# A change to a kernel

A Trainium2 kernel in Tile for eight cores. Each change is traced through the code before it is run; then its result is given, and at the end why.

## The inputs

From the reference program:

~~~python
D_MODEL = 1024
BATCH = 1
SEQ = 128
DEPTH = 2
DEC_BATCH = 1
DEC_SEQ = 512
PAST_LEN = 128
GRID_W = 64
HEAD_DIM = 64
NA_HEADS = 8
NA_WIDTH = NA_HEADS * HEAD_DIM
FNET_GROUPS = 4
FNET_GROUP_DIM = 128
FNET_WIDTH = FNET_GROUPS * FNET_GROUP_DIM
WIN_ROWS = 8
WIN_COLS = 16
D_FF = 2816
N_SUB = 3
N_MOD = 3 * N_SUB
IN_WIDTH = 3 * NA_WIDTH + FNET_WIDTH + 2 * D_MODEL
Q_BLOCK = 128
ATTN_SCALE = HEAD_DIM ** -0.5
ALPHA = (2 * DEPTH) ** 0.25
BETA = (8 * DEPTH) ** -0.25
LN_EPS = 1e-5
NEG_INF = -1e30
kernel_name = 'hybrid_fnet_natten_macaron_deepnorm_step'
_drawn_inputs = setup_float32
def setup_float32(seed: int = 0) -> dict:
    key = jax.random.key(0)
    ks = jax.random.split(key, 20)
    nrm = lambda k_, shape, s: jax.random.normal(k_, shape, jnp.float32) * s
    return {
        'x_prompt': nrm(ks[0], (BATCH, SEQ, D_MODEL), 1.0),
        'x_sample': nrm(ks[1], (DEC_BATCH, DEC_SEQ, D_MODEL), 1.0),
        'cache_k': nrm(ks[2], (DEC_BATCH, DEPTH, NA_HEADS, PAST_LEN, HEAD_DIM), 1.0),
        'cache_v': nrm(ks[3], (DEC_BATCH, DEPTH, NA_HEADS, PAST_LEN, HEAD_DIM), 1.0),
        'c': nrm(ks[4], (DEC_BATCH, D_MODEL), 1.0),
        'c_ctx': nrm(ks[5], (D_MODEL,), 1.0),
        'w_ada': nrm(ks[6], (DEPTH, D_MODEL, N_MOD * D_MODEL), 0.5 * D_MODEL ** -0.5),
        'b_ada': nrm(ks[7], (DEPTH, N_MOD * D_MODEL), 0.01),
        'ln_g': 1.0 + nrm(ks[8], (DEPTH, N_SUB, D_MODEL), 0.01),
        'ln_b': nrm(ks[9], (DEPTH, N_SUB, D_MODEL), 0.01),
        'w_ff1_up': nrm(ks[10], (DEPTH, D_MODEL, 2 * D_FF), D_MODEL ** -0.5),
        'w_ff1_down': nrm(ks[11], (DEPTH, D_FF, D_MODEL), BETA * D_FF ** -0.5),
        'w_in': nrm(ks[12], (DEPTH, D_MODEL, IN_WIDTH), D_MODEL ** -0.5),
        'rpb': nrm(ks[13], (DEPTH, NA_HEADS, 2 * WIN_ROWS - 1, 2 * WIN_COLS - 1), 0.02),
        'w_fourier': nrm(ks[14], (DEPTH, FNET_WIDTH, D_MODEL), BETA * FNET_WIDTH ** -0.5),
        'w_na_out': nrm(ks[15], (DEPTH, NA_WIDTH, D_MODEL), BETA * NA_WIDTH ** -0.5),
        'w_out': nrm(ks[16], (DEPTH, D_MODEL, D_MODEL), BETA * D_MODEL ** -0.5),
        'w_ff2_up': nrm(ks[17], (DEPTH, D_MODEL, 2 * D_FF), D_MODEL ** -0.5),
        'w_ff2_down': nrm(ks[18], (DEPTH, D_FF, D_MODEL), BETA * D_FF ** -0.5),
    }
def setup_float32(seed=0):
    import zlib
    import numpy as np
    out = dict(_drawn_inputs(seed))
    spreads = {}
    factors = {'cache_k': 8.0, 'cache_v': 8.0, 'b_ada': 4.264, 'rpb': 8.0, 'w_na_out': 3.68}
    for name, (base, spread) in spreads.items():
        noise = np.random.default_rng([zlib.crc32(name.encode()), seed]).standard_normal(out[name].shape)
        drawn = base * np.exp(spread * noise) if base else spread * noise
        out[name] = __import__('jax').numpy.asarray(drawn.astype(out[name].dtype))
    for name, factor in factors.items():
        out[name] = (out[name] * factor).astype(out[name].dtype)
    return out
def setup_inputs():
    return {k: jnp.asarray(v).astype(jnp.bfloat16) for k, v in setup_float32(0).items()}
~~~

## The kernel

This version passes the check below. Parts that the changes do not touch are left out, as marked.

~~~python
import numpy as np
import ml_dtypes
import concourse.bass as bass
from concourse import mybir
BF = mybir.dt.bfloat16
F32 = mybir.dt.float32
I32 = mybir.dt.int32
ALU = mybir.AluOpType
AF = mybir.ActivationFunctionType
AX_X = mybir.AxisListType.X
DEPTH, D, KC = 2, 1024, 8
FF, FFC = 2816, 352
FT = [(0, 128), (128, 256), (256, 352)]
TOK = 80
CHUNKS = [(0, 40), (40, 80)]
T = 40
N = 8 * T
# ... lines 18 to 24 stand in the diff
def input_shard_spec():
    return {
        "x_prompt": (None, ALL, None),
        "x_sample": (None, ALL, None),
# ... lines 29 to 34 left out
def _consts():
    bf = ml_dtypes.bfloat16
# ... lines 37 to 40 left out
    c128, s128 = np.cos(a) / np.sqrt(128), np.sin(a) / np.sqrt(128)
    cs = np.zeros((8, 128, 128))
    for r in range(8):
        h = (r % 2) * 64
        cs[r, :, :64] = c128[:, h:h + 64]
        cs[r, :, 64:] = s128[:, h:h + 64]
    c["csmix"] = cs.astype(bf)
# ... lines 48 to 62 stand in the diff
            q = 16 * jq + cl
            c0 = min(max(q - 8, 0), 48)
# ... lines 65 to 71 stand in the diff
    cn = {k: nc.inline_tensor(v, name="k_" + k) for k, v in _consts().items()}
    from contextlib import ExitStack
    with ExitStack() as es:
        E = lambda **kw: es.enter_context(tc.sbuf_pool(**kw))
        cp = E(name="cp", bufs=1)
# ... lines 77 to 80 left out
        sq = E(name="sq", bufs=1)
        ps_mm = es.enter_context(tc.psum_pool(name="psmm", bufs=5))
        ps_tr = es.enter_context(tc.psum_pool(name="pstr", bufs=2))
        ps_st = es.enter_context(tc.psum_pool(name="psst", bufs=1))
        def mm_tile():
            return ps_mm.tile([128, 512], F32, name="mm")
        def tr_tile():
            return ps_tr.tile([128, 1024], BF, name="tr")
# ... lines 89 to 94 left out
        def load(out, in_):
            d = nc.sync.dma_start(out=out, in_=in_)
            if gate_ins[0] is not None:
                tc.add_manual_dep(d.ins, gate_ins[0].ins.name, SYNC, reason="prefetch pacing")
        todo = []
        def pump(us, inst=None):
            if inst is not None:
                gate(inst)
            while todo and us > 0:
                cost, fn = todo.pop(0)
                us -= cost
                fn()
        ident = cp.tile([128, 128], BF, name="ident")
        ones = cp.tile([128, 128], BF, name="ones")
# ... lines 109 to 115 stand in the diff
        nc.scalar.dma_start(out=crow[0:8, :], in_=ins["c_ctx"][:].rearrange("(k p) -> k p", p=128))
        nc.scalar.dma_start(out=crow[8:16, :], in_=ins["c"][0].rearrange("(k p) -> k p", p=128))
        nc.vector.memset(ones[:], 1.0 / D)
        nc.vector.memset(qscale[0:64, :], 0.125)
        nc.vector.memset(qscale[64:128, :], 1.0)
        eps = cp.tile([128, 1], F32, name="eps")
        junk = cp.tile([128, 1], F32, name="junk")
        nc.vector.memset(eps[:], 1e-5)
        def act_set(fn):
            nc.scalar.activation(junk[:], eps[:], fn)
        HALF = (slice(0, 4), slice(4, 8))
        w_ada = ins["w_ada"]
        def load_ada(l, base, per, c0, c1, q):
            t = wa.tile([128, KC, 384], BF, name="ada")
            def go(k0, k1):
                load(t[:, k0:k1, 0:c1 - c0], w_ada[l, 128 * k0:128 * k1, bass.ds(pid * per + (base + c0), c1 - c0)].rearrange("(k p) n -> p k n", p=128))
            for k0, k1 in ((0, 4), (4, 8)):
                q.append((1.2, lambda k0=k0, k1=k1: go(k0, k1)))
# ... lines 134 to 141 stand in the diff
        csmix = cp.tile([128, 128], BF, name="csmix")
        dftp = cp.tile([128, 2, 128], BF, name="dftp")
        dfts = cp.tile([128, 2, 4, 512], BF, name="dfts")
        def load_ff(l, which, q):
            wu, wd = ins["w_ff%d_up" % which], ins["w_ff%d_down" % which]
# ... lines 147 to 149 left out
            def up(t, base, k0, k1):
                load(t[:, k0:k1, :], wu[l, 128 * k0:128 * k1, bass.ds(pid * FFC + base, FFC)].rearrange("(k p) n -> p k n", p=128))
            def down():
                load(d[:, 0:2, :], wd[l, 0:256, :].rearrange("(t p) n -> p t n", p=128))
                load(d[0:96, 2, :], wd[l, 256:352, :])
            q += [(1.1, lambda: up(g, FF, 0, 4)), (1.1, lambda: up(g, FF, 4, 8)), (1.1, lambda: up(a, 0, 0, 4)), (1.1, lambda: up(a, 0, 4, 8)), (2.2, down)]
            return a, g, d
        ff_w = {}
        at_w = {}
# ... lines 159 to 166 stand in the diff
        wo = cp.tile([128, KC, D], BF, name="wo")
        def load_attn(l, q):
            wi = ins["w_in"]
            qv = w1.tile([128, KC, 128], BF, name="wqv")
            k = w1.tile([128, KC, 64], BF, name="wk")
            f = w1.tile([128, KC, 128], BF, name="wf")
            gg = w1.tile([128, KC, 256], BF, name="wgg")
# ... lines 174 to 180 left out
            q += [(.75, lambda: col(qv[:, :, 0:64], 0, 64)), (.75, lambda: col(qv[:, :, 64:128], 1024, 64)), (.75, lambda: col(k[:], 512, 64)),
                  (1.5, lambda: col(f[:], 1536, 128, pid // 2)), (1.6, lambda: col(gg[:], 2048, 256))]
            q += [(1.6, lambda n=n, p0=p0, c0=c0: lnf(n, p0, c0)) for n, p0 in (("w_na_out", 0), ("w_fourier", 64)) for c0 in (0, 4)]
            q += [(1.6, lambda k0=k0: lwo(k0)) for k0 in (0, 2, 4, 6)]
            return dict(qv=qv, k=k, f=f, gg=gg, nf=nf)
        M0 = cp.tile([128, 8, 3, 2], F32, name="M0")
# ... lines 187 to 201 stand in the diff
            inc = cc.remote_dma_broadcast_einops(out_ap, in_ap, remote_sem=s, **pat)
            cc.wait_inc(s, inc, acquire=[acquire])
        AG = dict(repeat="R p f -> S p R f")
        A2A = dict(rearrange="R p S f -> S p R f")
        trx = tr_tile()
# ... lines 207 to 215 stand in the diff
                i = nc.vector.tensor_copy(raw[c][:, ks], xT[:, ks, CHUNKS[c][0]:CHUNKS[c][1]])
                send_u(c, h, raw[c])
            return i
        send_raw(0)
        tr = tr_tile()
        nc.tensor.transpose(tr[:, 72:88], crow[:], ident[0:16, 0:16])
        sc = cp.tile([128, 2, KC], BF, name="sc")
        nc.scalar.activation(sc[:].rearrange("p t k -> p (t k)"), tr[:, 72:88], AF.Silu)
        def ada_mm(pieces):
            pm = mm_tile()
# ... lines 226 to 240 left out
        cols = cp.tile([128, 240], F32, name="cols")
        nc.vector.tensor_copy(cols[:, 0:72], tr[:, 0:72])
        nc.vector.tensor_scalar(cols[:, 8:16], cols[:, 8:16], 1.0, None, ALU.add)
        def late_cols():
            tr = tr_tile()
# ... lines 246 to 269 left out
        def sub_params(l, i, nxt, gate=False):
            P = {}
            if gate:
                P["gate"] = gate_cols(l, i, 0.5)
            ag = sp.tile([128, 2, KC], F32, name="agb")
            nc.vector.tensor_scalar(ag[:, 0], lng(l, i), ALPHA, None, ALU.mult)
            nc.vector.tensor_scalar(ag[:, 1], lnb(l, i), ALPHA, None, ALU.mult)
            P["ag"] = ag
            if nxt:
                nl, ni = nxt
                g2 = sp.tile([128, KC, 2], F32, name="g2s")
                b2 = sp.tile([128, KC, 2], F32, name="b2s")
                scl = modv[nl][:, 3 * ni + 1]
                nc.vector.scalar_tensor_tensor(g2[:], scl, 1.0, lng(l, i).unsqueeze(2).broadcast_to([128, KC, 2]), ALU.add, ALU.mult)
                nc.vector.scalar_tensor_tensor(b2[:], scl, 1.0, lnb(l, i).unsqueeze(2).broadcast_to([128, KC, 2]), ALU.add, ALU.mult)
                nc.vector.tensor_tensor(b2[:], b2[:], modv[nl][:, 3 * ni], ALU.add)
# ... lines 286 to 313 stand in the diff
            a, b = CHUNKS[ch]
            for k in range(KC):
                shift, scale = (modv[0][:, m, k] for m in (0, 1))
                for kind, lo, hi in parts(a, b):
                    v = U[ch][:, k // 4, :, k % 4, lo:hi]
                    if (kind if ch == 0 else k % 2) or k > 4:
                        eng = nc.vector if kind else nc.gpsimd
                        i = eng.tensor_scalar(v, v, scale[:, kind:kind + 1], shift[:, kind:kind + 1], ALU.mult, ALU.add)
                    else:
                        nc.scalar.activation(v, v, AF.Identity, scale=scale[:, kind:kind + 1], bias=shift[:, kind:kind + 1])
            return i
        entry(0)
# ... lines 326 to 332 stand in the diff
            while any(streams):
                for x in streams:
                    if x:
                        x.pop(0)()
        class Norm:
# ... lines 338 to 343 stand in the diff
                if 0 in hs:
                    self.s = sq.tile([128, KC, w], F32, name=f"s{key}")
                    self.st = sp.tile([128, KC, 2, w], BF, name=f"st{w}")
                s, st = self.s, self.st
                for h in hs:
                    ks = HALF[h]
                    self.getp(h, s, self.P, self.a, self.b)
                    nc.scalar.activation(st[:, ks, 1, :], s[:, ks], AF.Square)
                    nc.vector.tensor_copy(st[:, ks, 0, :], s[:, ks])
            def stats(self):
                w = self.w
                pst = self.pst = ps_st.tile([128, 512], F32, name="pst")
                for k in range(KC):
                    nc.tensor.matmul(pst[:, 0:2 * w], lhsT=ones[:], rhs=self.st[:, k].rearrange("p s t -> p (s t)"), start=(k == 0), stop=(k == KC - 1))
            def wide(self, ap, n=KC):
                return ap.unsqueeze(1).broadcast_to([128, n, self.w])
            def center(self, eng, ks):
                P, w, d, u, mean = self.P, self.w, self.d, self.u, self.mean
# ... lines 362 to 367 left out
            def rsq(self, *others):
                key, P, pst, w = self.key, self.P, self.pst, self.w
# ... lines 370 to 395 left out
            def carry(self):
                if self.last is not None:
                    return
                P, w = self.P, self.w
                bt = lambda ap: ap.unsqueeze(2).broadcast_to([128, KC, w])
                x2 = sq.tile([128, KC, w], F32, name="x2")
                nc.gpsimd.tensor_tensor(x2[:], self.d[:], self.wide(self.rstd[:]), ALU.mult)
                nc.gpsimd.tensor_tensor(x2[:], x2[:], bt(P["ag"][:, 0]), ALU.mult)
                nc.gpsimd.tensor_tensor(AXT[:, :, self.a:self.b], x2[:], bt(P["ag"][:, 1]), ALU.add)
            def apply(self):
                key, P, u, w = self.key, self.P, self.u, self.w
                if self.last is None:
                    us = sq.tile([128, KC, w], BF, name=f"us{key}")
                else:
                    us = self.xo = sq.tile([128, KC, w], BF, name=f"xo{w}")
                def fin(eng, ks):
                    if self.last is None:
                        by_kind(eng, self.a, self.b, us[:, ks], u[:, ks], P["b2"][:, ks], ALU.add)
                    else:
                        eng.tensor_tensor(us[:, ks], u[:, ks], lnb(*self.last)[:, ks].unsqueeze(2).broadcast_to([128, 4, w]), ALU.add)
                for eng, ks in zip((nc.vector, nc.gpsimd), HALF):
# ... lines 417 to 426 stand in the diff
                for h, eng in enumerate((nc.scalar.copy, nc.vector.tensor_copy)):
                    tro = tr_tile()
                    for k in range(4):
                        nc.tensor.transpose(tro[0:w, 128 * k:128 * k + 128], xo[:, 4 * h + k, :], ident[:])
                    self.sent = eng(xsf[p0:p0 + w, 512 * h:512 * h + 512], tro[0:w, 0:512])
                xr = XR[p0:p0 + w]
                xchg(xr, xsf[p0:p0 + w, :], xr, **AG)
                def store(after=None):
                    for kind, lo, hi in parts(self.a, self.b):
                        if kind == 0:
                            d = nc.sync.dma_start(out=outs[0][0].rearrange("(r t) d -> t r d", t=16), in_=XR[0:16, :, :])
                        else:
                            c = self.a + lo - 16
                            d = nc.sync.dma_start(out=outs[1][0].rearrange("(r c) d -> c r d", c=64)[c:c + hi - lo], in_=XR[p0 + lo:p0 + hi])
# ... lines 441 to 449 stand in the diff
                self.w, self.cols, self.pe_sum, self.loads = ff_w[l, which], cols, pe_sum, loads
                self.p = {}
                self.h = [sq.tile([128, 3, 8 * (t1 - t0)], BF, name=f"h{c}") for c, (_, t0, t1) in enumerate(cols)]
                self.yr, off = [], [0, 0]
                for i, t0, t1 in cols:
                    n = 32 * (t1 - t0)
                    self.yr.append([YR[i][:, off[i] + h * n:off[i] + h * n + n].rearrange("p (r f) -> p r f", r=8) for h in range(2)])
# ... lines 457 to 462 stand in the diff
            def up_mm(self, ch, t):
                a_w, g_w, _ = self.w
                i, t0, t1 = self.cols[ch]
                f0, f1 = FT[t]
                m, n = f1 - f0, 8 * (t1 - t0)
                self.p[ch, t] = mm_tile(), mm_tile()
                for pt, w in zip(self.p[ch, t], (g_w, a_w)):
                    for k in range(KC):
                        nc.tensor.matmul(pt[0:m, 0:n], lhsT=w[:, k, f0:f1], rhs=U[i][:, k // 4, :, k % 4, t0:t1], start=(k == 0), stop=(k == KC - 1))
            def up_ew(self, ch, t):
                m, n = FT[t][1] - FT[t][0], 8 * self.norm[ch].w
                pg, pa = self.p[ch, t]
                sg = sp.tile([128, N], F32, name="sg")
                nc.scalar.activation(sg[0:m, 0:n], pg[0:m, 0:n], AF.Silu)
                def one():
                    i = nc.vector.tensor_tensor(self.h[ch][0:m, t, :], sg[0:m, 0:n], pa[0:m, 0:n], ALU.mult)
                    if t < 2 and ch < 2:
                        pump(self.loads[ch][t], i)
                return [one]
            def down(self, ch, n0, n1):
# ... lines 483 to 492 left out
                for n in range(n0, n1):
                    src = pys[n - n0][:, 0:8 * w].rearrange("p (r t) -> p r t", t=w)
# ... lines 495 to 502 left out
            def reduce(self, ch, h, s, P, a, b):
                yr, n = self.yr[ch][h], 4 * self.norm[ch].w
                if ch in self.pe_sum:
                    py = mm_tile()
# ... lines 507 to 518 left out
        def ffn_head(f, prev=None, late=None):
# ... lines 520 to 529 left out
            else:
                weave(f.up_ew(0, 0))
            f.up(0, 1)
            if prev:
                prev.stats()
                prev.rsq()
# ... lines 536 to 542 stand in the diff
            P = None if mid else params()
            if mid:
                mid()
            p = f.norm[0]
            f.up_mm(1, 0)
            p.gather(P, hs=(0,))
            weave(f.up_ew(1, 0))
            p.gather(hs=(1,))
            f.up_mm(1, 1)
            if not P:
                P = params()
                p.P = P
            p.stats()
            p.rsq(f.up_ew(1, 1))
# ... lines 557 to 569 stand in the diff
                self.l, self.W = l, at_w[l]
                self.qv = w1.tile([128, 640], BF, name="qv")
                self.kT = w1.tile([64, 640], BF, name="kT")
                self.fT = w1.tile([128, 640], BF, name="fT")
                self.oys = [sq.tile([128, 8, T], BF, name=f"oys{c}") for c in range(2)]
                self.gs = [sq.tile([128, 8, 2, T], BF, name=f"gs{c}") for c in range(2)]
                self.norm = [Norm(c, *CHUNKS[c], lambda *z, c=c: self.residual(c, *z)) for c in range(2)]
                self.pw = [[], []]
# ... lines 578 to 607 stand in the diff
                l, qv, kT = self.l, self.qv, self.kT
                tr = tr_tile()
                nc.tensor.transpose(tr[:, 0:64], qv[64:128, 0:128], ident[64:128, 64:128])
                trk = tr_tile()
                nc.tensor.transpose(trk[:, 0:64], kT[:, 0:128], ident[0:64, 0:64])
                kv = self.kv = sp.tile([128, 2, 64], BF, name="kv")
                nc.vector.tensor_copy(kv[:, 1], tr[:, 0:64])
                nc.vector.tensor_copy(kv[:, 0], trk[:, 0:64])
                xchg(KVR[l][:], kv[:].rearrange("p a b -> p (a b)"), KVR[l][:], **AG)
            def kv_out(self):
# ... lines 618 to 631 stand in the diff
                if j < 0:
                    nk = 128
                    nc.tensor.matmul(pS[:, 0:128], lhsT=qv[0:64, 0:128], rhs=kT[:, 0:128], start=True, stop=True)
                else:
# ... lines 636 to 642 stand in the diff
                pS, nk = self.S[j]
                nm = sq.tile([128, 1], F32, name=f"nm{j}")
                nc.vector.tensor_reduce(nm[:], pS[:, 0:nk], AX_X, ALU.max, negate=True)
                pr = sq.tile([128, 384], BF, name=f"pr{j}")
                sm = sq.tile([128, 1], F32, name=f"sm{j}")
                nc.scalar.activation(pr[:, 0:nk], pS[:, 0:nk], AF.Exp, bias=nm[:], accum_out=sm[:])
                self.S[j] = pr, sm, nk
            def soft_b(self, j):
                pr, sm, nk = self.S[j]
                ri = sq.tile([128, 1], F32, name=f"ri{j}")
                nc.vector.reciprocal(ri[:], sm[:])
                pump(1.1 if j > 1 else 0, nc.vector.tensor_scalar(pr[:, 0:nk], pr[:, 0:nk], ri[:], None, ALU.mult))
                self.S[j] = pr, nk
            def value(self, j):
                l = self.l
                pr, nk = self.S[j]
                tr = tr_tile()
                for t in range(nk // 128):
                    nc.tensor.transpose(tr[:, 128 * t:128 * t + 128], pr[:, 128 * t:128 * t + 128], ident[:])
                pT = sp.tile([128, 384], BF, name="pT")
                nc.vector.tensor_copy(pT[:, 0:nk], tr[:, 0:nk])
                self.S[j] = pT, nk
            def pv(self, j):
# ... lines 666 to 680 left out
                else:
                    c0 = 16 * j - 24
                    nc.scalar.copy(oys[1][0:64, :, c0:c0 + 16], o3)
            def mix_prompt(self):
                pm2 = mm_tile()
                fm = self.fmp = sq.tile([128, 128], BF, name="fmp")
                nc.tensor.matmul(pm2[:, 0:128], lhsT=self.fT[:, 0:128], rhs=csmix[:], start=True, stop=True)
                nc.vector.tensor_copy(fm[:], pm2[:, 0:128])
            def dft_prompt(self):
                py2 = mm_tile()
# ... lines 691 to 704 stand in the diff
                    for s in range(2):
                        nc.tensor.matmul(py[64:128, 0:n], lhsT=fm[:, t, 64 * s:64 * s + 64],
                                         rhs=dfts[:, s, t, :].rearrange("p (r c) -> p r c", c=64)[:, :, c0:c1],
                                         start=(t == 0 and s == 0), stop=(t == 3 and s == 1))
                p3 = py[64:128, 0:n].rearrange("p (r c) -> p r c", c=c1 - c0)
                nc.vector.tensor_copy(self.oys[ch][64:128, :, T - (c1 - c0):T], p3)
            def send_o(self, ch):
                xchg(OR[ch][:], self.oys[ch][:], OR[ch][:], **A2A)
            def branches(self, ch):
# ... lines 714 to 716 left out
                view = lambda pt: pt[:, 0:4 * T].rearrange("p (k t) -> p k t", k=4)
                for h, ks in enumerate(HALF):
                    pb, pa = mm_tile(), mm_tile()
# ... lines 720 to 738 left out
            def residual(self, ch, h, s, P, a, b):
                ks = HALF[h]
                by_kind(nc.vector, a, b, s[:, ks], self.pw[ch][h], P["gate"][:, ks], ALU.mult)
                nc.vector.tensor_tensor(s[:, ks], s[:, ks], AXT[:, ks, a:b], ALU.add)
        def attn_main(A, prev, params):
            A.qkvf(0, "qv")
# ... lines 745 to 795 stand in the diff
            A.gate_ew(1, 0)
            A.soft_b(2)
            A.soft_b(3)
            A.gate_ew(1, 1)
            act_set(AF.Sqrt)
            A.out(0)
# ... lines 802 to 807 stand in the diff
            n0.stats()
            A.pv(2)
            A.pv(3)
            A.send_o(1)
            n0.rsq()
            n0.apply()
# ... lines 814 to 818 left out
        def ffn_last(f, params, prev, late):
# ... lines 820 to 823 left out
            P = params()
# ... lines 825 to 829 left out
            n[0].stats()
            f.up_mm(2, 0)
            n[0].rsq(f.up_ew(2, 0))
            f.up(2, 1)
            n[0].apply()
            f.up(2, 2)
# ... lines 836 to 844 stand in the diff
            n[2].gather(P)
            store1 = n[1].flush()
            n[2].stats()
            n[2].rsq()
            n[2].apply()
# ... lines 850 to 864 stand in the diff
        todo += wo_late
# ... lines 866 to 879 stand in the diff
        f = FFN(0, 2)
        def mods2():
            ada_send(*ada_mm(ada2), M2, "2")
        def params2():
            fin_mods(1, 0, 9, M2)
# ... lines 885 to 894 stand in the diff
~~~

## The check

Each version is built for the chip and then run in the instruction-level simulator with its race detector on. The run must end, and the outputs must be finite and agree with the reference within bounds. A version can fail by a data race, a semaphore race, a deadlock, NaN or inf, wrong values, a read of memory that it has not written, or a refusal by the build. The simulator fills memory that was never written with NaN and refuses most reads of bytes that still belong to an earlier tile. Tile gives a tile its slot at its first write; tiles of one tag take their slots in the order in which the code first writes them, while other ready work may be reordered; a deadlock over slots is found when the kernel is built.

## Change 1, to the kernel above

~~~diff
--- before.py
+++ after.py
@@ -18,7 +18,8 @@
 ALPHA = (2 * DEPTH) ** 0.25
 WS = [0, 8, 24, 32]
 JT = [0, 1, 1, 2]
-OFFS = [15, 7, -1]
+OFFS = [0, -8, -16]
+PAD, RW = 16, 272
 NEG = -1e30
 ALL = ("core_a", "core_b", "hbm")
 GROUPS = [list(range(8))]
@@ -48,15 +49,9 @@
     c["dftp"] = np.stack([c128, -s128]).astype(bf)
     j = np.arange(512)
     a = 2 * np.pi * np.outer(j, j) / 512
-    c["dfts"] = (np.stack([np.cos(a), -np.sin(a)]) / np.sqrt(512)).astype(bf)
-    g = np.zeros((2, 124, 63, 8), np.float32)
-    for kt in range(2):
-        for rr in range(4):
-            for dc in range(31):
-                for m in range(63):
-                    if dc == 46 - m:
-                        g[kt, rr * 31 + dc, m, 7 - (kt * 4 + rr)] = 1.0
-    c["onehot"] = g.astype(bf)
+    d = np.stack([np.cos(a), -np.sin(a)]) / np.sqrt(512)
+    c["dfts"] = d.reshape(2, 8, 4, 16, 512).transpose(0, 2, 3, 1, 4).reshape(2, 512, 512).astype(bf)
+    c["flip"] = np.eye(128, dtype=np.float32)[::-1].astype(bf)
     mask = np.zeros((16, 8, 3, 32, 8), np.float32)
     for t, (jq, ws) in enumerate([(0, 0), (1, 8), (3, 32)]):
         for cl in range(16):
@@ -65,7 +60,7 @@
             for kl in range(32):
                 if not (c0 <= ws + kl < c0 + 16):
                     mask[cl, :, t, kl, :] = NEG
-    c["mask"] = mask.reshape(128, 3, 32, 8).astype(bf)
+    c["mask"] = mask.reshape(128, 3, 32, 8)[::-1].astype(bf)
     return c
 def kernel(tc, ins, outs):
     nc = tc.nc
@@ -109,7 +104,8 @@
         qscale = cp.tile([128, 1], F32, name="qscale")
         crow = cp.tile([16, 128], BF, name="crow")
         rows0 = cp.tile([72, 128], BF, name="rows0")
-        xrow = cp.tile([TOK, D], BF, name="xrow")
+        xsf = cp.tile([112, D], BF, name="xsf")
+        xrow = xsf[0:TOK]
         nc.scalar.dma_start(out=xrow[16:80, :], in_=ins["x_sample"][0])
         nc.scalar.dma_start(out=xrow[0:16, :], in_=ins["x_prompt"][0])
         nc.scalar.dma_start(out=ident[:], in_=cn["ident"][:])
@@ -134,8 +130,11 @@
             return t
         rows1 = cp.tile([72, 128], BF, name="rows1")
         rowsl = cp.tile([96, 128], BF, name="rowsl")
-        rp = cp.tile([16, 248], BF, name="rp")
-        ohot = cp.tile([124, 2, 63, 8], BF, name="ohot")
+        rpad = cp.tile([2, 512], BF, name="rpad")
+        nc.vector.memset(rpad[:], 0.0)
+        rbuf = nc.dram_tensor("rpb_padded", [2, 512], BF)
+        bx = cp.tile([128, DEPTH, RW], BF, name="bx")
+        flip = cp.tile([128, 128], BF, name="flip")
         maskt = cp.tile([128, 3, 32, 8], BF, name="maskt")
         kctx = cp.tile([128, DEPTH, 64], BF, name="kctx")
         vctx = cp.tile([128, DEPTH, 64], BF, name="vctx")
@@ -159,8 +158,8 @@
         ada0 = load_ada(0, 0, 384, 0, 384, todo)
         ff_w[0, 1] = load_ff(0, 1, todo)
         pump(3)
+        load(rpad[:, PAD:PAD + 465], ins["rpb"][:].rearrange("l h a b -> (l h) (a b)"))
         load(rows0[:], ins["b_ada"][0].rearrange("(r p) -> r p", p=128))
-        rpb_ap = ins["rpb"][:]
         late = [(.1, lambda: load(rowsl[0:48, :], ins["ln_g"][:].rearrange("l i (k p) -> (l i k) p", p=128))),
                 (.1, lambda: load(rowsl[48:96, :], ins["ln_b"][:].rearrange("l i (k p) -> (l i k) p", p=128))),
                 (.1, lambda: load(rows1[:], ins["b_ada"][1].rearrange("(r p) -> r p", p=128)))]
@@ -187,15 +186,16 @@
         M1 = cp.tile([128, 8, 6, 2], F32, name="M1")
         M2 = cp.tile([128, 8, 9, 2], F32, name="M2")
         U = [cp.tile([128, 2, 8, 4, T], BF, name=f"U{c}") for c in range(2)]
+        UA = cp.tile([128, 2, 8, 4, 24], BF, name="UA")
+        UB = cp.tile([128, 2, 8, 4, 16], BF, name="UB")
         YR = [cp.tile([128, 16 * N // 2], BF, name=f"YR{c}") for c in range(2)]
         OR = [cp.tile([128, 8, T], BF, name=f"OR{c}") for c in range(2)]
         GR = [cp.tile([128, 8, 2, T], BF, name=f"GR{c}") for c in range(2)]
         XR = wo
         KVR = [cp.tile([128, 8, 128], BF, name="KVR")] * 2
-        shared = [M0, M1, M2, *U, *YR, *OR, *GR, XR, KVR[0]]
-        xsf = cp.tile([112, D], BF, name="xsf")
+        shared = [M0, M1, M2, *U, UA, UB, *YR, *OR, *GR, XR, KVR[0]]
         AXT = cp.tile([128, KC, TOK], F32, name="AXT")
-        cc = es.enter_context(tc.collective(replica_groups=GROUPS, shared_outs=[t[:] for t in shared], sems=64))
+        cc = es.enter_context(tc.collective(replica_groups=GROUPS, shared_outs=[t[:] for t in shared], sems=72))
         sem_it = iter(cc.sems)
         def xchg(out_ap, in_ap, acquire, **pat):
             s = next(sem_it)
@@ -207,9 +207,9 @@
         xT = trx[:, 0:KC * TOK].rearrange("p (k t) -> p k t", k=KC)
         for k in range(KC):
             nc.tensor.transpose(xT[:, k, :], xrow[:, 128 * k:128 * k + 128], ident[0:80, 0:80])
-        raw = [cp.tile([128, KC, T], BF, name=f"raw{c}") for c in range(2)]
+        raw = [sq.tile([128, KC, T], BF, name=f"us{c}") for c in range(2)]
         def send_u(ch, h, us):
-            dst = U[ch][:, h]
+            dst = (ch if not isinstance(ch, int) else U[ch])[:, h]
             xchg(dst.rearrange("p r k t -> p r (k t)"), us[:, HALF[h]].rearrange("p k t -> p (k t)"), dst, **AG)
         def send_raw(c):
             for h, ks in enumerate(HALF):
@@ -286,28 +286,19 @@
                 P["g2"] = g2
                 P["b2"] = b2
             return P
-        r2 = cp.tile([124, 2, 16], BF, name="r2")
-        def bias_prep():
+        def bias_rows():
+            for l in range(DEPTH):
+                load(bx[:, l, :], bass.AP(tensor=rbuf[:].tensor, offset=512 * l, ap=[[1, 16], [31, 8], [1, RW]]))
+        def bias_add():
+            for l in range(DEPTH):
+                for jt in range(3):
+                    row = bx[:, l, PAD + OFFS[jt]:]
+                    nc.gpsimd.tensor_tensor(bias[:, l, jt], bass.AP(tensor=row.tensor, offset=row.offset, ap=[row.ap[0], [1, 32], [31, 8]]), maskt[:, jt], ALU.add)
+        def cached_keys():
             tr = tr_tile()
             for l in range(DEPTH):
                 nc.tensor.transpose(tr[0:64, 128 * l:128 * l + 128], kctx[:, l, :], ident[:])
-            for kt in range(2):
-                nc.tensor.transpose(tr[0:124, 256 + 16 * kt:272 + 16 * kt], rp[:, 124 * kt:124 * kt + 124], ident[0:16, 0:16])
             nc.vector.tensor_copy(kcT[:], tr[0:64, 0:256].rearrange("p (l j) -> p l j", l=2))
-            nc.vector.tensor_copy(r2[:], tr[0:124, 256:288].rearrange("p (t n) -> p t n", t=2))
-        def bias_mm(jt):
-            pb = mm_tile()
-            for kl in range(32):
-                m0 = 46 - kl - OFFS[jt]
-                for kt in range(2):
-                    nc.tensor.matmul(pb[:, 16 * kl:16 * kl + 16], lhsT=ohot[:, kt, m0:m0 + 16, :].rearrange("p m r -> p (m r)"), rhs=r2[:, kt, :],
-                                     start=(kt == 0), stop=(kt == 1))
-            def finish():
-                for l in range(DEPTH):
-                    src = pb[:].rearrange("p (kl l kr) -> p l kl kr", l=2, kr=8)[:, l]
-                    i = nc.vector.tensor_tensor(bias[:, l, jt], src, maskt[:, jt], ALU.add)
-                pump(1.6, i)
-            return finish
         bias = cp.tile([128, DEPTH, 3, 32, 8], BF, name="bias")
         fin_mods(0, 0, 3, M0)
         def entry(ch):
@@ -326,7 +317,7 @@
         pump(9, send_raw(1))
         nc.scalar.mul(AXT[:], xT, ALPHA)
         ada1 = [(load_ada(0, 3072, 768, 384 * i, 384 * i + 384, todo), 3) for i in range(2)]
-        todo += late
+        todo += late + [(.1, lambda: load(rbuf[:], rpad[:])), (.6, lambda: load(maskt[:], cn["mask"][:]))]
         kcT = cp.tile([64, DEPTH, 128], BF, name="kcT")
         def weave(*streams):
             streams = [list(x) for x in streams]
@@ -338,6 +329,7 @@
             def __init__(self, key, a, b, getp, last=None):
                 self.key, self.a, self.b, self.w, self.getp, self.last, self.P = key, a, b, b - a, getp, last, None
                 self.fast = False
+                self.dst = U[min(key, 1)]
             def gather(self, P=None, hs=(0, 1)):
                 key, w = self.key, self.w
                 self.P = P or self.P
@@ -417,10 +409,10 @@
                     eng.tensor_tensor(u[:, ks], u[:, ks], self.wide(self.rstd[:], 4), ALU.mult)
                 fin(nc.vector, HALF[0])
                 if self.last is None:
-                    send_u(key, 0, us)
+                    send_u(self.dst, 0, us)
                 fin(nc.gpsimd, HALF[1])
                 if self.last is None:
-                    send_u(key, 1, us)
+                    send_u(self.dst, 1, us)
             def flush(self):
                 key, w, xo = self.key, self.w, self.xo
                 p0 = (0, 64, 96)[key]
@@ -441,9 +433,10 @@
                         if after is not None:
                             tc.add_manual_dep(d.ins, after.ins.name, SYNC, reason="behind the last exchange")
                 return store
-        def proj(pt, w, u, m):
+        def proj(pt, w, u, m, o=0):
+            n = 8 * u.shape[-1]
             for k in range(KC):
-                nc.tensor.matmul(pt[0:m, 0:N], lhsT=w[:, k, :], rhs=u[:, k // 4, :, k % 4, :], start=(k == 0), stop=(k == KC - 1))
+                nc.tensor.matmul(pt[0:m, o:o + n], lhsT=w[:, k, :], rhs=u[:, k // 4, :, k % 4, :], start=(k == 0), stop=(k == KC - 1))
         class FFN:
             def __init__(self, l, which, last=None, cols=((0, 0, T), (1, 0, T)), pe_sum=(), loads=((3.2, 3.2), (3.2, 3.2))):
                 self.gt = gate_cols(l, 2 * (which - 1), 0.5)
@@ -457,6 +450,8 @@
                     off[i] += 2 * n
                 self.norm = [Norm(c, CHUNKS[i][0] + t0, CHUNKS[i][0] + t1, lambda *z, c=c: self.reduce(c, *z), last)
                              for c, (i, t0, t1) in enumerate(cols)]
+                if len(cols) == 3 and last is None:
+                    self.norm[1].dst, self.norm[2].dst = UA, UB
             def up(self, ch, t):
                 self.up_mm(ch, t)
                 weave(self.up_ew(ch, t))
@@ -536,7 +531,7 @@
                 prev.apply()
                 prev.carry()
             f.up(0, 2)
-        def ffn_main(f, params, prev=None, mid=None, late=None, fast=False):
+        def ffn_main(f, params, prev=None, late=None, mid=None):
             ffn_head(f, prev, late)
             f.down(0, 0, 4)
             f.down(0, 4, 8)
@@ -557,13 +552,46 @@
             p.apply()
             p.carry()
             f.up(1, 2)
-            if fast:
-                act_set(AF.Sqrt)
             f.down(1, 0, 4)
             f.down(1, 4, 8)
             f.norm[1].P = P
-            f.norm[1].fast = fast
-        rview = lambda t, p0, p1: t[p0:p1, 128:640].rearrange("p (r c) -> p r c", c=64)
+        def ffn_three(f, params, prev=None, late=None, mid=None):
+            ffn_head(f, prev, late)
+            f.down(0, 0, 4)
+            f.down(0, 4, 8)
+            P = None if mid else params()
+            if mid:
+                mid()
+            n = f.norm
+            f.up_mm(1, 0)
+            n[0].gather(P, hs=(0,))
+            weave(f.up_ew(1, 0))
+            n[0].gather(hs=(1,))
+            f.up(1, 1)
+            f.up(1, 2)
+            if not P:
+                P = params()
+                n[0].P = P
+            n[0].stats()
+            f.down(1, 0, 4)
+            n[0].rsq()
+            n[0].apply()
+            n[0].carry()
+            f.down(1, 4, 8)
+            f.up(2, 0)
+            f.up(2, 1)
+            f.up(2, 2)
+            n[1].gather(P)
+            f.down(2, 0, 4)
+            n[1].stats()
+            f.down(2, 4, 8)
+            act_set(AF.Sqrt)
+            n[1].fast = n[2].fast = True
+            n[1].rsq()
+            n[1].apply()
+            n[1].carry()
+            n[2].P = P
+        PIECES = ((U[0], 0, 24), (UA, 24, 48), (UB, 48, 64))
         cview = lambda t, p0, p1: t[p0:p1, 128:640].rearrange("p (c r) -> p r c", r=8)
         class Attn:
             def __init__(self, l):
@@ -578,30 +606,41 @@
                 self.pg = {}
                 self.mg = [sq.tile([128, KC, T], BF, name=f"mg{c}") for c in range(2)]
                 self.S = {}
-            def qkvf(self, ch, which):
+                self.vv = sq.tile([128, 8, 64], BF, name="vv")
+                self.fm = sq.tile([128, 4, 128], BF, name="fm")
+            def qkvf(self, c, which):
+                u, c0, c1 = PIECES[c]
                 src = mm_tile()
                 m = 64 if which == "k" else 128
-                proj(src, self.W[which], U[ch], m)
-                s3 = src[0:m, 0:N].rearrange("p (r t) -> p r t", t=T)
+                proj(src, self.W[which], u, m)
+                s3 = src[0:m, 0:8 * u.shape[-1]].rearrange("p (r t) -> p r t", r=8)
                 dst = dict(qv=self.qv, k=self.kT, f=self.fT)[which]
-                view = rview if which == "f" else cview
                 fn = dict(qv=lambda o, s: nc.vector.tensor_scalar(o, s, qscale[:], None, ALU.mult),
                           k=lambda o, s: nc.vector.tensor_copy(o, s), f=lambda o, s: nc.scalar.copy(o, s))[which]
-                if ch == 0:
+                if c == 0:
                     fn(dst[0:m, 0:128].rearrange("p (r t) -> p r t", t=16), s3[:, :, 0:16])
-                    i = fn(view(dst, 0, m)[:, :, 0:24], s3[:, :, 16:40])
-                    if which == "k":
-                        pump(4.3, i)
-                else:
-                    pump(1.6, fn(view(dst, 0, m)[:, :, 24:64], s3))
+                    s3 = s3[:, :, 16:40]
+                i = fn(cview(dst, 0, m)[:, :, c0:c1], s3)
+                if c == 0 and which == "k":
+                    pump(4.3, i)
+                elif c == 2:
+                    pump(3.2, i)
             def gate_mm(self, ch, i_, st=False):
                 pg = self.pg[ch, i_] = ps_st.tile([128, 512], F32, name="pst") if st else mm_tile()
-                proj(pg, self.W["gg"][:, :, 128 * i_:128 * i_ + 128], U[ch], 128)
+                w = self.W["gg"][:, :, 128 * i_:128 * i_ + 128]
+                if ch == 0:
+                    proj(pg, w, U[0], 128)
+                else:
+                    proj(pg, w, UA, 128)
+                    proj(pg, w, UB, 128, o=192)
             def gate_ew(self, ch, i_):
                 pg = self.pg[ch, i_]
                 g = sp.tile([128, N], F32, name="sg")
                 nc.scalar.activation(g[:], pg[:, 0:N], AF.Tanh, scale=0.5)
-                pump(1.6, nc.vector.tensor_scalar(self.gs[ch][:, :, i_, :], g[:].rearrange("p (r t) -> p r t", t=T), 1.0, None, ALU.add))
+                for t0, t1 in ((0, T),) if ch == 0 else ((0, 24), (24, T)):
+                    i = nc.vector.tensor_scalar(self.gs[ch][:, :, i_, t0:t1], g[:, 8 * t0:8 * t1].rearrange("p (r t) -> p r t", r=8), 1.0, None, ALU.add)
+                if ch == 1:
+                    pump(1.6, i)
                 if i_ == 1:
                     xchg(GR[ch][:].rearrange("p r g t -> p r (g t)"), self.gs[ch][:].rearrange("p r g t -> p r (g t)"), GR[ch][:], **A2A)
             def kv_prompt(self):
@@ -618,14 +657,13 @@
                 l = self.l
                 nc.sync.dma_start(out=outs[2][0, l].rearrange("h t d -> t h d"), in_=KVR[l][:, :, 0:64])
                 nc.sync.dma_start(out=outs[3][0, l].rearrange("h t d -> t h d"), in_=KVR[l][:, :, 64:128])
-            def v_sample(self):
+            def v_sample(self, j0, j1):
                 tr = tr_tile()
-                for j in range(4):
+                for j in range(j0, j1):
                     for hh in range(2):
-                        o = 64 * (2 * j + hh)
+                        o = 64 * (2 * (j - j0) + hh)
                         nc.tensor.transpose(tr[:, o:o + 64], self.qv[64:128, 128 + 8 * WS[j] + 128 * hh:256 + 8 * WS[j] + 128 * hh], ident[64:128, 64:128])
-                vv = self.vv = sq.tile([128, 8, 64], BF, name="vv")
-                nc.vector.tensor_copy(vv[:], tr[:, 0:512].rearrange("p (a b) -> p a b", b=64))
+                nc.vector.tensor_copy(self.vv[:, 2 * j0:2 * j1], tr[:, 0:128 * (j1 - j0)].rearrange("p (a b) -> p a b", b=64))
             def score(self, j):
                 l, qv, kT = self.l, self.qv, self.kT
                 pS = mm_tile()
@@ -636,7 +674,7 @@
                     nk = 384
                     q = qv[0:64, 128 + 128 * j:256 + 128 * j]
                     nc.tensor.matmul(pS[:, 0:256], lhsT=q, rhs=kT[:, 128 + 8 * WS[j]:384 + 8 * WS[j]], start=True, stop=False)
-                    nc.tensor.matmul(pS[:, 0:256], lhsT=ident[:], rhs=bias[:, l, JT[j]].rearrange("p a b -> p (a b)"), start=False, stop=True)
+                    nc.tensor.matmul(pS[:, 0:256], lhsT=flip[:], rhs=bias[:, l, JT[j]].rearrange("p a b -> p (a b)"), start=False, stop=True)
                     nc.tensor.matmul(pS[:, 256:384], lhsT=q, rhs=kcT[:, l, :], start=True, stop=True)
                 self.S[j] = pS, nk
             def soft_a(self, j):
@@ -691,14 +729,13 @@
                 for s in range(2):
                     nc.tensor.matmul(py2[64:128, 0:128], lhsT=self.fmp[:, 64 * s:64 * s + 64], rhs=dftp[:, s, :], start=(s == 0), stop=(s == 1))
                 nc.vector.tensor_copy(self.oys[0][64:128, :, 0:16], py2[64:128, 0:128].rearrange("p (r t) -> p r t", t=16))
-            def mix_sample(self):
+            def mix_sample(self, t0, t1):
                 pm = mm_tile()
-                fm = self.fm = sq.tile([128, 4, 128], BF, name="fm")
-                for t in range(4):
+                for t in range(t0, t1):
                     nc.tensor.matmul(pm[:, 128 * t:128 * t + 128], lhsT=self.fT[:, 128 + 128 * t:256 + 128 * t], rhs=csmix[:], start=True, stop=True)
-                nc.scalar.copy(fm[:], pm[:].rearrange("p (a b) -> p a b", a=4))
-            def dft_sample(self, ch):
-                py, fm = mm_tile(), self.fm
+                nc.scalar.copy(self.fm[:, t0:t1], pm[:, 128 * t0:128 * t1].rearrange("p (a b) -> p a b", b=128))
+            def dft_sample(self, ch, st=False):
+                py, fm = ps_st.tile([128, 512], F32, name="pst") if st else mm_tile(), self.fm
                 c0, c1 = ((0, 24), (24, 64))[ch]
                 n = 8 * (c1 - c0)
                 for t in range(4):
@@ -745,51 +782,49 @@
             A.qkvf(0, "k")
             A.qkvf(0, "f")
             if A.l == 0:
-                bias_prep()
+                cached_keys()
             prev.gather()
             A.gate_mm(0, 0)
             prev.stats()
-            A.gate_mm(0, 1)
             prev.rsq()
             prev.apply()
-            A.gate_ew(0, 0)
-            A.gate_ew(0, 1)
+            A.qkvf(1, "qv")
+            A.qkvf(1, "k")
             A.score(-1)
             A.kv_prompt()
             A.mix_prompt()
+            A.gate_ew(0, 0)
             A.soft_a(-1)
             prev.carry()
-            fin = [bias_mm(0), bias_mm(1)] if A.l == 0 else []
-            A.soft_b(-1)
-            for fn in fin:
-                fn()
-            A.qkvf(1, "qv")
-            A.qkvf(1, "k")
-            A.dft_prompt()
-            A.value(-1)
             A.score(0)
             A.soft_a(0)
-            A.pv(-1)
             A.qkvf(1, "f")
             A.score(1)
             A.soft_a(1)
-            A.v_sample()
-            A.mix_sample()
+            A.v_sample(0, 2)
+            A.soft_b(-1)
+            A.dft_prompt()
+            A.value(-1)
+            A.gate_mm(0, 1)
             A.soft_b(0)
             A.soft_b(1)
-            A.score(2)
-            if A.l == 0:
-                bias_mm(2)()
-            A.score(3)
+            A.qkvf(2, "f")
+            A.pv(-1)
             A.value(0)
             A.value(1)
-            A.dft_sample(0)
+            A.gate_ew(0, 1)
+            A.mix_sample(0, 4)
             A.pv(0)
             A.pv(1)
+            A.qkvf(2, "qv")
+            A.dft_sample(0)
             A.send_o(0)
+            A.qkvf(2, "k")
+            A.score(2)
+            A.soft_a(2)
+            A.score(3)
+            A.soft_a(3)
             A.gate_mm(1, 0, st=True)
-            A.soft_a(2)
-            A.soft_a(3)
             P = params()
             A.branches(0)
             A.gate_mm(1, 1)
@@ -802,6 +837,7 @@
             n0 = A.norm[0]
             n0.fast = True
             n0.gather(P)
+            A.v_sample(2, 4)
             A.value(2)
             A.value(3)
             A.dft_sample(1)
@@ -836,9 +872,9 @@
             f.down(2, 0, 4)
             f.down(2, 4, 8)
             n[0].flush()()
-            act_set(AF.Sqrt)
             n[1].fast = n[2].fast = True
             n[1].gather(P)
+            act_set(AF.Sqrt)
             n[1].stats()
             n[1].rsq()
             n[1].apply()
@@ -850,15 +886,14 @@
             store2 = n[2].flush()
             store1(n[2].sent)
             store2()
+        todo.append((.5, bias_rows))
         at_w[0] = load_attn(0, todo)
         wo_late = todo[-8:]
         del todo[-8:]
         todo += [(.2, lambda: load(csmix[:], cn["csmix"][bass.ds(pid, 1)].rearrange("o p n -> (o p) n"))),
                  (.4, lambda: load(dftp[:], cn["dftp"][:].rearrange("s p n -> p s n"))),
-                 (.1, lambda: load(rp[:], bass.AP(tensor=rpb_ap.tensor, offset=rpb_ap.offset, ap=[[465, 2], [31, 8], [1, 248]]))),
-                 (.7, lambda: load(ohot[:], cn["onehot"][:].rearrange("t p m r -> p t m r"))),
+                 (.2, lambda: load(flip[:], cn["flip"][:])),
                  (.2, lambda: load(kctx[:], ins["cache_k"][0, :, 0].rearrange("l j d -> j l d"))),
-                 (.6, lambda: load(maskt[:], cn["mask"][:])),
                  (.2, lambda: load(vctx[:], ins["cache_v"][0, :, 0].rearrange("l j d -> j l d"))),
                  (1.6, lambda: load(dfts[:, 0], cn["dfts"][0].rearrange("(t p) n -> p t n", p=128))),
                  (1.6, lambda: load(dfts[:, 1], cn["dfts"][1].rearrange("(t p) n -> p t n", p=128)))]
@@ -866,14 +901,15 @@
         def mods1():
             late_cols()
             ada_send(*ada_mm(ada1), M1, "1")
+            bias_add()
         def params0():
             fin_mods(0, 3, 9, M1)
             return sub_params(0, 0, (0, 1))
-        f = FFN(0, 1, pe_sum=(1,), loads=((5.2, 0), (4.5, 4)))
-        ffn_main(f, params0, mid=mods1, late=lambda: entry(1), fast=True)
+        f = FFN(0, 1, cols=((0, 0, T), (1, 0, 24), (1, 24, T)), pe_sum=(1, 2), loads=((5.2, 0), (4.5, 4)))
+        ffn_three(f, params0, mid=mods1, late=lambda: entry(1))
         ff_w[0, 2] = load_ff(0, 2, todo)
         A = Attn(0)
-        attn_main(A, f.norm[1], lambda: sub_params(0, 1, (0, 2), True))
+        attn_main(A, f.norm[2], lambda: sub_params(0, 1, (0, 2), True))
         ada2 = [(load_ada(1, 0, 1152, 384 * i, 384 * i + 384, todo), 3) for i in range(3)]
         ff_w[1, 1] = load_ff(1, 1, todo)
         at_w[1] = load_attn(1, todo)
@@ -885,10 +921,10 @@
             return sub_params(0, 2, (1, 0))
         ffn_main(f, params2, prev=A.norm[1], mid=mods2, late=lambda: A.out(1))
         prev = f.norm[1]
-        f = FFN(1, 1, pe_sum=(1,))
-        ffn_main(f, lambda: sub_params(1, 0, (1, 1)), prev=prev, fast=True)
+        f = FFN(1, 1, cols=((0, 0, T), (1, 0, 24), (1, 24, T)), pe_sum=(1, 2))
+        ffn_three(f, lambda: sub_params(1, 0, (1, 1)), prev=prev)
         ff_w[1, 2] = load_ff(1, 2, todo)
         A = Attn(1)
-        attn_main(A, f.norm[1], lambda: sub_params(1, 1, (1, 2), True))
+        attn_main(A, f.norm[2], lambda: sub_params(1, 1, (1, 2), True))
         f = FFN(1, 2, last=(1, 2), cols=((0, 0, T), (1, 0, 24), (1, 24, T)), pe_sum=(0, 1, 2))
         ffn_last(f, lambda: sub_params(1, 2, None), A.norm[1], lambda: A.out(1))
~~~

### Trace

1. The hunks in order.
 - Constants: `OFFS = [0, -8, -16]`, `PAD, RW = 16, 272`; dfts rows permuted, onehot dropped, flip added, mask reversed over partitions.
 - Tiles: `xrow` becomes `xsf[0:TOK]`; new `rpad`, DRAM `rbuf`, `bx`, `flip`; new shared `UA`, `UB`; sems 64 to 72; `raw` moves to sq tags `us0`, `us1`.
 - `bias_prep`/`bias_mm` become `bias_rows`, `bias_add`, `cached_keys`; `late` gains the rbuf and mask loads.
 - `Norm.dst`, `proj` with an offset, new `ffn_three`, three `PIECES` for `qkvf`, split gates, split `v_sample` and `mix_sample`, `flip` in `score`, new order in `attn_main`.
 - Tail: `todo.append((.5, bias_rows))`; `bias_add()` inside `mods1`; both first FFNs use three column groups.

2. Bias index. `bx` partition p holds cl' + 31·kr' + i of the padded table, with cl' in 0..15 and kr' in 0..7. Flipping by `flip` gives query (cl, r) the row cl' = 15−cl, kr' = 7−r. The value used is rpb at 31·(7−r+kr) + 15 − cl + OFFS + kl. Column offsets ws − 16·jq are 0, 8−16 = −8, 24−32 = −8 and 32−48 = −16, which match `OFFS` under `JT`. The old onehot gave dr = kr+7−r and dc = kl+OFF−cl with OFF 15, 7, −1, the same numbers. The values agree.

3. Bounds. The DRAM read reaches 15 + 217 + 271 = 503 of 512. The SBUF read reaches 16 + 31 + 217 = 264 of 272 at OFFS 0, and starts at 0 at OFFS −16. The hand-built SBUF pattern keeps `row.ap[0]` as its partition dim and steps 1 and 31 inside the row, which satisfies the Trainium skill's SBUF page on partitions coming from dim 0 alone. `nc.vector.memset(rpad[:], 0.0)` covers the borders; both inputs of the GpSimd add are in SBUF.

4. Flip matmul. `lhsT=flip[:]` selects bias row 127−m for output row m, and the reversed mask matches. Zero times −1e30 is zero, so nothing becomes NaN.

5. dfts and layout. `fT` now uses `cview`, column-major with r inner, so token position is c·8+r. The constant reshapes (8, 4, 16) rows to (t, c, r): row t·128 + c_in·8 + r, with c = 16t + c_in. This is the order of `fT[:, 128+128*t:...]`. The output columns remain r·64+c. This agrees.

6. Pieces. `PIECES` widths are 24 plus 16 prompt columns, 24 and 16. `proj(pg, w, UB, 128, o=192)` writes columns 192:320 after 8·24 = 192, both in one 2 KiB bank of 512 fp32. The second group's start clears bits of the whole bank, but the first group is already complete and its data stays. `gate_ew` reads 8·t0:8·t1 = 0:192 and 192:320. Does `score(0)` run ahead of its keys? It needs columns 0..31, and pieces 0 and 1 give 0..47; `score(1)` needs 8..39; scores 2 and 3 come after `qkvf(2, ...)`. `v_sample(0, 2)` likewise. Closed.

7. Semaphore count from the printed exchanges: 4 raw, 3 ada, 12 per three-part FFN (twice), 8 for the middle FFN, 9 per attention (twice), 9 for the last: 66, under 72.

8. PSUM slots in `attn_main`: `gate_mm(0, 0)` holds one mm until `gate_ew(0, 0)`, with `score(-1)` as another and the projections passing through; five bufs suffice. `gate_mm(1, 0, st=True)` takes the one pst, and `gate_ew(1, 0)` reads it before `n0.stats()`.

9. New reads against loads. `bias_add` reads `bx` and `maskt`. Who writes them before? Only entries of `todo`, issued when `pump` pops them; a Python-time order decides whether the write is traced before the read. Counting follows.
 - At first `todo` holds ada0 (1.2, 1.2) and ff (1.1 four times, 2.2). `pump(3)` pops 1.2, 1.2, 1.1, leaving 5.5; `pump(9, send_raw(1))` drains whatever of it is left by then.
 - Then come ada1: four of 1.2 = 4.8; `late`: three of .1; rbuf .1; maskt .6; then `bias_rows` .5; then attention weights.

10. Pumps before `mods1`. `ffn_three` runs `ffn_head`, i.e. `up_ew(0, 0)`, `f.up(0, 1)`, `f.up(0, 2)`, then two downs, then `mid()`. In `up_ew`, `if t < 2 and ch < 2: pump(self.loads[ch][t], i)` with `loads=((5.2, 0), (4.5, 4))`.
 - t = 0: 5.2 − 4.8 = 0.4, then three of .1 leave about 0.1, then rbuf takes it to about zero. In floating point 2.8 − 1.2 is slightly under 1.6, so the balance ends just below zero and the loop stops. Even if it ended just above, maskt alone would go, at .6, and stop.
 - t = 1: `pump(0)` pops nothing, because `us > 0` is false.
 - t = 2: no pump.
 Either way `bias_rows` is still in the list when `mid()` is called.

11. Does something in between pump more? `late_cols`, `ada_mm`, `ada_send`, parts of `down` and part of `ffn_head` are left out; those lines cannot be read. The printed budgets fit having none there: 5.2 just covers 4.8 + .3, which the old `mods1` needed, and 3.2 + 3.2 in the middle FFN pops exactly the six ada2 loads before `mods2`. The next printed pump is `up_ew(1, 0)` with 4.5, which follows `mid()`.

12. Consequence. `bias_add` is traced with `bx[:, l, PAD + OFFS[jt]:]` as an input that has no write yet, and `maskt` the same. Tile orders by traced accesses, so the later DMA can only be placed after this read. The six adds read bytes never written for them, on every schedule. The finding stands on the printed pumps.

13. Remaining places. `load(rbuf[:], rpad[:])` precedes `bias_rows` in list order, both on the sync queue. The Trainium skill says two DMAs on one queue are not ordered, so the dependency must come from Tile's tracking of that DRAM tensor; no printed line decides it. Later reads are covered: after ch 1's 8.5 and the 4.3 of `qkvf(0, "k")`, `kctx` and `flip` need only 7.45 from the list, and `nf` needs about 17.3 against 22.4 by `branches(0)`.

14. Weighing. The bias arithmetic, layouts, PSUM use and semaphores hold. The first fault expected is the read of `bx` (and `maskt`) in `bias_add` ahead of their loads; a race over `rbuf` is only possible. A pump in unprinted code could cancel the first. The forecast is a read of memory that was never written.

Verdict before the run: it reads memory that it has not written, or goes out of bounds (chance of passing: 40 in 100).

### Result

The version read memory that it had not written, or went out of bounds.

~~~text
concourse.bass_interp.WorkerFailure: Worker process crashed during simulation: 1 (exit code 1), 2 (exit code 1), 3 (exit code 1), 4 (exit code 1), 5 (exit code 1), 6 (exit code 1), 7 (exit code 1), 8 (exit code 1)
Worker 1 raised RuntimeError: Attempt to read data for sbuf tensor bx_146 (id: 17) accessed memory that's uninitialized
(The other workers' errors are in this exception's `raised`, and on stderr.)
~~~

## Trying a fix

Steps 10 to 12 found this fault: the tensor `bx_146` in worker 1's message is `bx`, which `bias_add` reads in `mods1` before `bias_rows` is popped. Moving the call into `params0`, after the 4.5 pump, puts it behind both `bias_rows` and the `maskt` load.

~~~diff
--- before.py
+++ after.py
@@ -902,7 +902,7 @@
             late_cols()
             ada_send(*ada_mm(ada1), M1, "1")
-            bias_add()
         def params0():
             fin_mods(0, 3, 9, M1)
+            bias_add()
             return sub_params(0, 0, (0, 1))
         f = FFN(0, 1, cols=((0, 0, T), (1, 0, 24), (1, 24, T)), pe_sum=(1, 2), loads=((5.2, 0), (4.5, 4)))
~~~

At most .6 for `maskt` and .5 for `bias_rows` remain when `mods1` ends, and the pump of 4.5 in `up_ew(1, 0)` takes both before `params0` is called. `score(0)` still comes later, so `bias` is written in time. No tile or semaphore is added. The remaining risk is a fault hidden so far, above all the DRAM round trip through `rbuf`, whose write and read are ordered only if Tile tracks that tensor. Passing is more likely than not. Chance of passing: 66 in 100.

The patched version passed the check.

The run confirms the placement: behind the pump of 4.5 the adds find `bx` and `maskt` written, so the patch cures the fault; the patched version was not run on a chip. The six adds come later in code order and now stand before `n[0]`'s GpSimd work. The `l == 0` branch of `attn_main`, beside `cached_keys()`, would serve too. The forecast's "remain" counts only the entries up to `bias_rows`; the attention loads remain behind them.

## Why change 1 failed

A read is ordered only behind writes already issued in code order, and a queued closure issues nothing until `pump` pops it. The rule comes from the code and the run. Before the change `bias_prep` and `bias_mm` stood in `attn_main`, behind all the pumps of the first FFN.

On a chip (not run) the adds would take leftover SBUF bytes, and `bias`, built once, would be wrong in both layers.

The trace in hindsight. Steps 9 to 12 decided it and hold, step 10 most. Step 1 slips in one phrase: the rbuf and mask loads join `todo` beside `late`; `late` itself gains nothing.

Step 7's terms add up to 66, but it is wrong to call all of them printed exchanges: those of `down` and `ada_send` stand in left-out lines. Step 11 said that the left-out lines cannot be read, and step 14 that a pump there could cancel the fault; the failing run settles that none pops `bias_rows` before the read.

Step 13's doubt over `rbuf`, written by one sync DMA and read by another, concerns lines that the patched version keeps. The detector reported nothing there, so no race showed in the simulator; how the pair is ordered is not printed, and the chip is not settled by that.

To carry over. When loads are queued as closures and popped by a cost budget, add up the budgets paid before each read whose place, or whose load's place in the queue, has changed, and check that the closure writing its operand has been popped by then in code order.
